# A change to a kernel

A Trainium2 kernel in raw Bass. Each change is traced through the code before it is run; then its result is given, and at the end why.

## The inputs

From the reference program:

~~~python
D_MODEL = 1024
BATCH = 1
SEQ = 256
DEPTH = 2
CTX_LEN = 256
GRID_W = 64
N_MIXERS = 2
N_HEADS = 16
N_KV_HEADS = 4
HEAD_DIM = D_MODEL // N_HEADS
KV_GROUP = N_HEADS // N_KV_HEADS
ROPE_PAIRS_PER_AXIS = HEAD_DIM // 4
ROPE_THETA = 10000.0
Q_BLOCK = 128
CONV_WIDTH = 31
CONV_PAD = CONV_WIDTH // 2
D_FF = (((8 * D_MODEL + 2) // 3 + 255) // 256) * 256
N_CONV_LAYERS = (DEPTH + N_MIXERS - 1) // N_MIXERS
N_ATTN_LAYERS = DEPTH // N_MIXERS
N_MOD = 6
EPS = 1e-6
HEAD_DIM_2 = 64
ROPE_DIMS = HEAD_DIM_2 // 4
ROPE_THETA_2 = 500000.0
CONV_W = 3
CONV_WIDTH_2 = 512
DIFF_HEADS = 4
DIFF_V_DIM = 2 * HEAD_DIM_2
NSA_HEADS = 8
NSA_GROUPS = 2
NSA_HPG = NSA_HEADS // NSA_GROUPS
CMP_BLOCK = 32
CMP_STRIDE = 16
SEL_BLOCK = 64
SEL_TOPK = 16
N_LOCAL_SEL = 2
WINDOW = 512
PHI_HIDDEN = 128
BRANCH_WIDTH = 512
N_BRANCHES = 3
D_FF_2 = 2816
ALPHA = (2 * DEPTH) ** 0.25
BETA = (8 * DEPTH) ** -0.25
LN_EPS = 1e-5
NEG = -1e30
BIG = 1e30
D_IN = sum(COL_SIZES)
def setup_inputs(seed=0):
    out = dict(first_inputs(seed))
    for name, value in second_inputs(seed + 1).items():
        if name != "x":
            out[name + "_2"] = value
    return out
def setup_inputs(seed=0):
    import zlib
    import numpy as np
    out = dict(_drawn_inputs(seed))
    spreads = {}
    factors = {'conv_b_pw1': 8.0,
     'conv_b_dw': 7.356,
     'conv_ln_b': 8.0,
     'conv_b_pw2': 6.771,
     'attn_q_g': 8.0,
     'attn_k_g': 8.0,
     'diff_subln_2': 8.0,
     'nsa_cmp_pos_2': 7.119,
     'ffn_conv_b_2': 6.073}
    for name, (base, spread) in spreads.items():
        noise = np.random.default_rng([zlib.crc32(name.encode()), seed]).standard_normal(out[name].shape)
        drawn = base * np.exp(spread * noise) if base else spread * noise
        out[name] = __import__('jax').numpy.asarray(drawn.astype(out[name].dtype))
    for name, factor in factors.items():
        out[name] = (out[name] * factor).astype(out[name].dtype)
    return out
~~~

## The kernel

This version passes the check below. Parts that the changes do not touch are left out, as marked.

~~~python
import numpy as np
from contextlib import ExitStack
import concourse.bass as bass
from concourse import mybir
F32 = mybir.dt.float32
F32R = mybir.dt.float32r
ACT = mybir.ActivationFunctionType
ALU = mybir.AluOpType
AX = mybir.AxisListType.X
D = 1024
T = 256
FT = 22
PIECE = 1024
NRAW = 7
NPIECE = 5
# ... lines 16 to 39 left out
def stream_blocks():
    b = []
    def group(tiles, k0=0, kt=8):
        for k in range(k0, k0 + kt):
            b.extend(("w", name, idx, k * 128, c0, 128, 128) for name, idx, c0 in tiles)
    def run(tiles, first, k0=0, kt=8, then=()):
        group(tiles[:first], k0, kt)
        mod(*then)
        for t in tiles[first:]:
            group([t], k0, kt)
    def cols(name, idx, c0, n, width):
        b.extend(("w", name, idx, k * 128, c0, n, width) for k in range(8))
    def mod(*names):
        for name in names:
            for g in mod_groups(name):
                b.extend(("raw", "w_mod", (g // 12,), k * 128, g % 12 * 512, 512, 512) for k in range(8))
    def ffn(up, down, l, parts, then=()):
        j0 = 0
        for n in parts:
            run([(name, (l,), c0 + j * 128) for j in range(j0, j0 + n) for name, c0 in up], FIRST, then=() if j0 else then)
            run([(down, (l,), m * 128) for m in range(8)], FIRST, j0, n)
            j0 += n
    w13 = (("ffn_w1", 0), ("ffn_w3", 0))
    pw1 = [("conv_w_pw1", (0,), (o + j) * 128) for j in range(8) for o in (8, 0)]
    mod("S0")
    group(pw1[:FIRST], 0, 4)
    mod("S1")
    group(pw1[:FIRST], 4, 4)
    for t in pw1[FIRST:]:
# ... lines 69 to 78 stand in the diff
    for l in range(2):
        def z(*tiles, first=1):
            run([("w_in_2", (l,), c0) for c0 in tiles], first)
        z(*[o + 128 * m for m in range(4) for o in (2048, 1536)], first=FIRST)
        cols("w_in_2", (l,), 2560, 512, 512)
        z(*[128 * m for m in (28, 29, 30, 32)])
        for k in range(8):
            b.append(("vvg", "w_in_2", (l,), k * 128, 0, 280, 512))
        for kv in range(2):
            for k in range(16):
                b.append(("raw", "nsa_phi_w1_2", (l, kv), k * 128, 0, 128, 128))
# ... lines 90 to 100 left out
    out, at = [], 0
# ... lines 102 to 109 left out
    off, at = {}, 0
# ... lines 111 to 125 left out
    off, at = {}, 0
# ... lines 127 to 136 left out
    def sig(self, name, *points):
        if name not in self.sems:
            self.sems[name] = self.make(name)
        self.value[name] = self.value.get(name, 0) + 1
        for p in points:
            assert not self.final or self.point[p] == (name, self.value[name]), p
            assert self.final or p not in self.point, p
            self.point[p] = (name, self.value[name])
        return self.sems[name]
    def on(self, *point):
        if not self.final:
            return None, 0
        name, v = self.point[point]
        return self.sems[name], v
# ... lines 151 to 154 left out
        self.e, self.got = e, {}
    def wait_ge(self, s, v):
        if s is not None and v > self.got.get(id(s), 0):
            self.e.wait_ge(s, v)
            self.got[id(s)] = v
# ... lines 160 to 165 left out
class Slots:
    def __init__(self, ev):
        self.ev, self.bufs, self.turn, self.held, self.until, self.before = ev, {}, {}, {}, {}, {}
# ... lines 169 to 171 left out
    def take(self, stage, name, key, *until):
        if not self.ev.final:
            kind, ids, aps = self.bufs[stage, name]
# ... lines 175 to 188 left out
    def at(self, key):
        if key not in self.until:
            return next(iter(self.until.values()))[1]
        return self.until[key][1]
def build(nc, wstream, vecs_d, const_d, xin, out):
# ... lines 194 to 206 left out
    with ctx:
# ... lines 208 to 212 left out
        X = sb("X", [128, 2, 8, T])
# ... lines 214 to 218 left out
        MOD = sb("MOD", [128, 2, 48, 2])
# ... lines 220 to 225 left out
        def overlay(*specs):
            held = [nc.sbuf_tensor(name, shape, dt) for name, shape, dt in specs]
            got = [h.__enter__() for h in held]
# ... lines 229 to 233 left out
        K1h, K1l, V1 = overlay(("K1h", [128, 4, 512], F32R), ("K1l", [128, 4, 512], F32R), ("V1", [128, 4, 4, 64], F32))
# ... lines 235 to 237 left out
        FH = [overlay((f"fh{l}", [128, 16, T], F32R), (f"fl{l}", [128, 16, T], F32R)) for l in range(2)]
        banks = [ctx.enter_context(nc.psum_tensor(f"pb{i}", [128, 512], F32)) for i in range(8)]
        ev = Events(lambda name: ctx.enter_context(nc.semaphore(name)))
        sig, on, now = ev.sig, ev.on, ev.now
# ... lines 242 to 247 left out
        slots = Slots(ev)
# ... lines 249 to 255 left out
        slots.place(-2, "pst", "bank", [7], [banks[7][:, :]])
# ... lines 257 to 262 left out
        def scratch(stage, **rings):
            for name, ids in rings.items():
                slots.place(stage, name, "tmp", ids, [tmpb[:, i, :] for i in ids])
        scratch(1, row=[0], sq=[1, 2, 3], acc=[4], t=[5, 6, 7], s=[8, 9, 10])
        scratch(1.02, part=[4, 5, 6, 7])
        scratch(1.06, ct=[5, 6, 7])
        scratch(1.1, sq=[1, 2, 3, 0], acc=[4], accb=[5], accc=[6], xz=[7, 10], root=[8, 9])
        scratch(1.2, rt=[1, 2, 3, 10], mt=[4, 5, 6, 7])
# ... lines 271 to 277 stand in the diff
            scratch(9 + 10 * l, r=[2, 3, 4, 5, 6, 7, 8, 9, 10])
            scratch(10 + 10 * l, r=[0, 1, 4], kb=[2, 3], p=[5, 6, 7], aT=[8, 9], dsq=[10])
            scratch(10.5 + 10 * l, ht=[2], gl=[3])
            scratch(11 + 10 * l, fa=[7, 8], cp=[9], cr=[10])
            scratch(11.5 + 10 * l, p=[0, 1, 2, 7], nT=[3, 4, 5, 6, 9, 10])
            scratch(12 + 10 * l, mg=[0, 1, 2], g2=[3, 4])
            scratch(13 + 10 * l, acc=[5], ds=[6], sq=[0, 1, 2, 3, 4], t=[7, 8, 9, 10])
            scratch(14 + 10 * l, cv=[0, 1, 2, 3, 4])
            scratch(15 + 10 * l, acc=[5], ds=[6], sq=[0, 1, 2, 3, 4], t=[7, 8, 9, 10])
# ... lines 287 to 293 left out
        def f32(ap):
            return ap.bitcast(F32)
        def H2(k):
# ... lines 297 to 329 left out
        tile_turn, turn_tag = {}, {}
        def reach(key, ahead):
            s = tile_turn[key]
            if ahead is None:
                return min(s + AHEAD, stretch_end[s])
            return min(s + ahead, len(split_of) - 1)
        def on_pool(s):
            tag = turn_tag.get(s, "")
            if s in [tile_turn[key] + 5 for key in (("wo2", 0, 7), ("wo2", 1, 7), ("down2", 0, 1, 7))]:
                return True
            if tag == "wo" and s <= tile_turn["q", 7] + 5:
                return False
# ... lines 342 to 348 stand in the diff
                return s % 3 == 2
            return False
        def sync(e):
            w = Seen(e)
            def load(dst, src, s):
                e.dma_start(dst, src).then_inc(s, 16)
            nv0, nc0 = voff["conv_b_pw1"], coff["ones"]
            load(VEC[:, 0:nv0], vecs_d[:, 0:nv0], s_vec)
            for p in range(npiece):
                if p >= NRAW:
                    if p - NRAW in israw:
                        w.wait_ge(*on("wdone", p - NRAW))
                    else:
                        w.wait_ge(*on("lo", p - NRAW))
# ... lines 363 to 374 left out
        def tensor(e):
# ... lines 376 to 380 left out
            def block(kind):
                raw_ = kind == "raw"
                p, o, width, last, got = queue[raw_][at[raw_]]
                at[raw_] += 1
                assert got == kind, (got, kind, at)
                return p, o, last
            def bank(ring, key, *until):
                for u in slots.take(part[0], ring, key, *until):
                    w.wait_ge(*u)
                return slots.at(key)
            def warm(dst, n):
# ... lines 392 to 398 stand in the diff
                    xh, xl = src(k)
                    held = []
                    for ti, key in enumerate(keys):
                        p, o, last = block("w")
                        hi, lo = (x[:, turn_of[p] % NPIECE, o:o + 128] for x in (whi, wlo))
# ... lines 404 to 421 stand in the diff
                    between(k)
            def lin(keys, kt, src, n, xon, until=None, between=lambda k: None, idle=0):
                got = [bank("pm", ("lin",) + key, *(until(key) if until else [("ev",) + key])) for key in keys]
                warm(got[0], idle)
                for k in range(kt):
                    for ti, key in enumerate(keys):
                        p, o, last = block("w")
                        hi, lo = (x[:, turn_of[p] % NPIECE, o:o + 128] for x in (whi, wlo))
                        turn_tag.setdefault(turn_of[p], key[0])
                        for key_ in keys:
                            tile_turn[key_] = turn_of[p]
                        xh, xl = src(k)
                        dst = got[ti][:, 0:n]
                        w.wait_ge(*on("lo", p))
                        for point in xon(k):
                            w.wait_ge(*on(*point))
                        e.matmul(dst, hi, xh, start=k == 0, stop=False)
                        e.matmul(dst, hi, xl, start=False, stop=False)
                        i = e.matmul(dst, lo, xh, start=False, stop=k == kt - 1)
                        points = ([("wdone", p)] if last else []) + ([("lin",) + key] if k == kt - 1 else [])
                        if points:
                            i.then_inc(sig("pe_lin", *points), 1)
                    between(k)
            def singles(keys, first, kt, src, n, high, low, between=lambda k: None, idle=0):
# ... lines 446 to 452 stand in the diff
                    hi, lo = (x[:, turn_of[p] % NPIECE, o:o + n] for x in (whi, wlo))
                    turn_tag.setdefault(turn_of[p], key)
                    tile_turn[key,] = turn_of[p]
                    xh, xl = src(k)
                    w.wait_ge(*on("lo", p))
                    for point in xon(k):
                        w.wait_ge(*on(*point))
                    for s in range(tiles):
                        xa, xb = xh[:, s * 128:(s + 1) * 128], xl[:, s * 128:(s + 1) * 128]
                        e.matmul(got[s][:, 0:n], xa, hi, start=k == 0, stop=False)
                        e.matmul(got[s][:, 0:n], xb, hi, start=False, stop=False)
                        i = e.matmul(got[s][:, 0:n], xa, lo, start=False, stop=k == 7)
# ... lines 465 to 470 stand in the diff
                    w.wait_ge(*on("sil"))
                    bank("pst" if name[0] == "T" or name == "S1" else "pm", ("mod", name), ("row", name))
                dst = slots.at(("mod", name))
                pieces = []
                for q in range(2):
                    pieces.append(block("raw")[0])
                    block("raw")
# ... lines 478 to 480 left out
                last = m == n - 1 and half == 1
                for c in range(4):
                    p = pieces[c // 2]
                    i = e.matmul(dst[32 * c:32 * c + 32, :], csz[:, 4 * half + c, o:o + 32],
                                 raw[:, p % NRAW, (c % 2) * 512:(c % 2 + 1) * 512], start=m == half == 0, stop=last)
# ... lines 486 to 590 left out
            def hx(S):
                return lambda k: [("xl", S, k)]
            def hh(S):
                return lambda k: [("xh", S, k)]
# ... lines 595 to 611 left out
            got = [bank("conv", ("conv", r), ("fin", 4 + r)) for r in range(4)]
# ... lines 613 to 675 left out
            def ffn(l, parts, n, S, Yk):
                src = H2 if n == 512 else H1
                j0 = 0
                for pi, cnt in enumerate(parts):
# ... lines 680 to 687 left out
                    lin_first(downs[:FIRST], *dargs[:3], lambda k: [("hidh", l, j0 + k)], dargs[3])
# ... lines 689 to 694 left out
                if l:
                    acc_sums(Yk, n)
            ffn(0, FFN0, 512, "n1", "y1")
            feed("A")
            bite(1)
            sums3("y1", "r1", lambda: bite(1))
            widen("y1", 512, ("rdone", "r1", 7))
# ... lines 702 to 709 stand in the diff
                b = bank("pt", ("spread", key), ("scaled", key))
                wide = slots.at(("wide", key))
                w.wait_ge(*on("wide", key))
# ... lines 713 to 723 stand in the diff
                if j == 0:
                    bank("pst", ("stat", "q"), ("root", "q"))
                b, t = slots.at(("stat", "q")), slots.at(("sq", ("q", j)))
                w.wait_ge(*on("sq", ("q", j)))
                for c in range(2):
# ... lines 729 to 740 stand in the diff
            feed("T0", "T1")
            bite(2)
            def a_scores(n0):
                for n in (n0, n0 + 1):
                    bank("pm", ("as", n), ("aexp", n))
                h, qt = pair_item(n0)
                w.wait_ge(*on("q1l", h // 2))
                g = h // 4
                w.wait_ge(*on("k1l", g // 2))
                w.wait_ge(*on("k1s", g // 2))
                for t in range(3):
                    for n in (n0, n0 + 1):
                        rows = slice(64 * (n % 2), 64 * (n % 2) + 64)
                        q = Q1(h // 2)[t == 1][rows, qt * 128:(qt + 1) * 128]
                        k = (K1l if t == 2 else K1h)[rows, 2 * (g // 2) + (n % 2 != g % 2), :]
# ... lines 756 to 765 left out
            def a_values(hp):
                b = bank("pm", ("ao", hp), ("otl", hp))
                w.wait_ge(*on("vh", 3))
                for n in range(4 * hp, 4 * hp + 4):
                    w.wait_ge(*on("pt", n))
# ... lines 771 to 804 left out
            for l in range(2):
                DQ, DK, DV, NQ, KD, VD, YCh, YCl = MIX[l]
                xon = (lambda k: [("xp", k)]) if l == 0 else (lambda k: [("lnl", 0, 2, k)])
# ... lines 808 to 816 left out
                def early(i):
# ... lines 818 to 821 left out
                    elif what[0] == "hidden":
                        b = bank("pst", ("hidrow", l), ("hidcopy", l))
                        for kv in range(2):
                            kb3 = slots.at(("kb", l, kv)).rearrange("p (l m) -> p l m", l=16)
                            w.wait_ge(*on("kbp", l, kv))
                            for half in range(2):
                                p, o, last = block("raw")
# ... lines 829 to 920 left out
                def c_turn(qt):
                    s3 = slots.at(("cp", l, qt))[:, 0:120].rearrange("p (h n) -> p h n", h=8)
                    w.wait_ge(*on("cn", l, qt))
                    for hh in range(2):
# ... lines 925 to 927 left out
                        i_.then_inc(sig("pe_cmp", ("ct", l, qt, hh)), 1)
# ... lines 929 to 988 left out
                for m in range(8):
                    zlin(("mz", m))
                    for br in range(3):
                        if br < 2:
                            src, xo = (lambda k, br=br: YA(4 * br + k)), (lambda k, br=br: [("yal", l, 4 * br + k)])
                        else:
                            src, xo = (lambda k: (YCh[:, k, :], YCl[:, k, :])), (lambda k: [("ycl", l, k)])
# ... lines 996 to 1031 left out
                for pi, cnt in enumerate(FFN1):
# ... lines 1033 to 1035 left out
                    src = lambda k: (FH[l][0][:, k, :], FH[l][1][:, k, :])
                    xh = lambda k: [("fh", l, j0 + k)]
# ... lines 1038 to 1044 left out
        def scalar(e):
# ... lines 1046 to 1048 left out
            def hi_to(key, ahead=None):
                for s in range(nxt[0], reach(key, ahead) + 1):
                    p = split_of[s]
                    w.wait_ge(*landed(p))
                    if s >= NPIECE:
                        w.wait_ge(*on("wdone", split_of[s - NPIECE]))
                    e.activation(whi[:, s % NPIECE, :], raw[:, p % NRAW, :], ACT.Copy).then_inc(sig("act_hi", ("hi", p)), 1)
                    nxt[0] = s + 1
# ... lines 1057 to 1063 left out
            def row(stage, name):
                t = buf(stage, "row", ("row", name), ("modtr", name))
                w.wait_ge(*on("modmm", name))
                e.activation(t, slots.at(("mod", name)), ACT.Copy).then_inc(sig("act_mod", ("row", name)), 1)
            def root(S, cols, until, eps="eps6"):
# ... lines 1069 to 1071 left out
                e.activation(t[:, 0:cols], slots.at(("stat", S))[:, 0:cols], ACT.Sqrt, bias=con(eps)).then_inc(
                    sig("act_root", ("root", S)), 1)
            def root4(S, n):
# ... lines 1075 to 1077 left out
                e.activation(t[:, 0:n // 4], slots.at(("stat", S))[:, 0:n // 4], ACT.Sqrt, bias=con("eps6")).then_inc(
                    sig("act_root", ("root", S)), 1)
            def acc_square(stage, S, k, src, shape=lambda t: t, last=7):
# ... lines 1081 to 1084 left out
                e.activation(shape(t), src, ACT.Square).then_inc(sig("act_sq", ("sq", S, k)), 1)
# ... lines 1086 to 1096 left out
            def root_y(stage, S, R):
# ... lines 1098 to 1100 left out
                e.activation(t[:, 0:128], slots.at(("stat", S))[:, 0:128], ACT.Sqrt, bias=con("eps6")).then_inc(
# ... lines 1102 to 1107 left out
            def x_square(R, k, n):
                t = buf(1 if n == 512 else 4, "sq", ("sq", R, k), ("sums", R) if k == 7 else ("xsum", R, k))
                w.wait_ge(*on("x", R, k))
                src = X[:, 0:2, k, :] if n == 512 else X[:, 0, k, :]
                e.activation(two(t) if n == 512 else t[:, 0:T], src, ACT.Square).then_inc(sig("act_sq", ("sq", R, k)), 1)
            def modulated(S, l, shift, segs, k):
                t = slots.at(("mt", S, k))
                w.wait_ge(*on("mod", l, 2 * shift + k // 4))
# ... lines 1116 to 1119 left out
                i.then_inc(sig("act_x", ("xh", S, k)), 1)
# ... lines 1121 to 1129 left out
            e.activation(XM[:, :], slots.at(("stat", "x0"))[:, 0:128], ACT.Copy).then_inc(sig("act_root", ("xm",)), 1)
# ... lines 1131 to 1162 left out
            e.activation(t[:, 0:128], slots.at(("stat", "cs"))[:, 0:128], ACT.Copy, scale=4.0).then_inc(
# ... lines 1164 to 1166 left out
            e.activation(t, slots.at(("spread", "cs")), ACT.Copy, scale=-1.0).then_inc(sig("act_ev", ("shift",)), 1)
# ... lines 1168 to 1179 left out
            e.activation(t[:, 256:384], slots.at(("stat", "cz"))[:, 0:128], ACT.Square).then_inc(sig("act_root", ("cm2",)), 1)
# ... lines 1181 to 1183 left out
            for k in range(8):
# ... lines 1185 to 1189 left out
                e.activation(H2(k)[0], t, ACT.Copy).then_inc(sig("act_x", ("xh", "cn", k)), 1)
# ... lines 1191 to 1219 left out
            def ffn(l, parts, n, Yk, stage):
                j0 = 0
                for pi, cnt in enumerate(parts):
                    def hidden(j):
# ... lines 1224 to 1226 left out
                        e.activation(hid(l, j - j0, n)[0], slots.at(("fs", l, j))[:, 0:n], ACT.Copy).then_inc(
# ... lines 1228 to 1245 left out
                    for m in range(8):
                        y = Y[:, m * 512:m * 512 + n]
                        hi_to(("down", l, pi, m))
                        if pi == 0:
                            w.wait_ge(*on("lin", "down", l, pi, m))
                            e.activation(y, slots.at(("lin", "down", l, pi, m))[:, 0:n], ACT.Copy).then_inc(
# ... lines 1252 to 1259 left out
                                z_square(stage, Yk, m, 3)
                    j0 += cnt
                    if pi < len(parts) - 1:
                        hi_to(("down", l, pi, 7), 5)
            ffn(0, FFN0, 512, "y1", 1.3)
            root_y(1.4, "y1", "r1")
            root_x(1.4, "y1", "r1")
# ... lines 1267 to 1272 stand in the diff
                w.wait_ge(*on("lin", *key))
                if key[0] == "k":
                    e.activation(t[:, 0:n], bk, ACT.Copy)
                else:
                    e.activation(t[:, 0:n], bk, ACT.Identity, scale=vec("attn_q_g"))
                t = buf(2, "hq", ("sq", key), ("sums", key))
                e.activation(t[:, 0:n], bk, ACT.Square).then_inc(sig("act_ev", ("ev",) + key, ("sq", key)), 1)
            def q_hi(j):
# ... lines 1281 to 1305 stand in the diff
            q_hi(6)
            q_hi(7)
            def lam_exp(l):
                o = lam_at[l]
                w.wait_ge(*on("lamsum", l))
                e.activation(SM[:, o + 4:o + 6], slots.at(("lamsum", l))[:, 0:2], ACT.Exp).then_inc(sig("act_lam", ("lamexp", l)), 1)
            def turned(P):
                for n in (2 * P - 3, 2 * P - 4) if 0 <= P - 2 < 16 else ():
# ... lines 1314 to 1317 left out
                    e.activation(probs(h)[:, :, qt * 128:(qt + 1) * 128],
                                 slots.at(("at", n)).rearrange("p (s q) -> p s q", s=4), ACT.Copy).then_inc(
                        sig("act_att", ("pt", n)), 1)
            for P in range(20):
# ... lines 1322 to 1331 left out
                if P > 3 and P % 2 == 0 and P < 20:
                    hp = P // 2 - 2
                    if hp < 8:
                        w.wait_ge(*on("ao", hp))
                        e.activation(Q1(hp)[0], slots.at(("ao", hp))[:, 0:T], ACT.Copy).then_inc(sig("act_o", ("oth", hp)), 1)
# ... lines 1337 to 1343 left out
            for m in range(8):
# ... lines 1345 to 1347 left out
                e.activation(y, slots.at(("lin", "wo", m))[:, 0:T], ACT.Copy).then_inc(sig("act_ev", ("ev", "wo", m)), 1)
# ... lines 1349 to 1357 left out
            for k in range(8):
                w.wait_ge(*on("x", "r3", k))
                e.activation(XS(k)[0], X[:, 0, k, :], ACT.Copy).then_inc(sig("act_x", ("xph", k)), 1)
            for l in range(2):
                DQ, DK, DV, NQ, KD, VD, YCh, YCl = MIX[l]
                st = 10 + 10 * l
                def copied(key, *until):
# ... lines 1365 to 1368 left out
                    e.activation(unrolled(l, key), slots.at(("lin", "z", l, key))[:, 0:T], ACT.Copy).then_inc(
# ... lines 1370 to 1376 left out
                for s in range(2):
                    w.wait_ge(*on("lin", dvn, s))
                    e.activation(DV[:, s, :], slots.at(("lin", dvn, s)), ACT.Copy).then_inc(sig("act_ev", ("dv", l, s)), 1)
                hi_to((dvn,), 5)
                def early(i):
# ... lines 1382 to 1397 left out
                    else:
                        t = buf(st + 0.5, "ht", ("hidt", l), ("hid", l))
                        w.wait_ge(*on("hidrow", l))
                        e.activation(t[:, 0:256], slots.at(("hidrow", l))[:, 0:256], ACT.Copy).then_inc(
# ... lines 1402 to 1409 left out
                def hidden_w2():
# ... lines 1411 to 1413 left out
                    e.activation(cmp_v, b[0:15, 64:192], ACT.Copy).then_inc(sig("act_cmp", ("cmpc", l)), 1)
                for n in range(11):
                    if n < len(EARLY) and EARLY[n][0] not in ("values", "hidden"):
                        hi_to(("z", l, EARLY[n]))
                    if 0 <= n - 2 < 8 and n % 2:
                        h = (n - 2) // 2
                        w.wait_ge(*on("do", l, h))
                        e.activation(DQ[:, h, :], slots.at(("do", l, h))[:, 0:T], ACT.Copy).then_inc(sig("act_o", ("doe", l, h)), 1)
# ... lines 1422 to 1440 left out
                    if 0 <= n - 1 < 8:
# ... lines 1442 to 1445 left out
                        e.activation(two(slots.at(("aT", l, h)))[:, 0:qt + 1, qt * 128:(qt + 1) * 128],
                                     slots.at(("dt", l, n - 1))[:, 0:128 * (qt + 1)].rearrange("p (s q) -> p s q", q=128),
                                     ACT.Copy).then_inc(sig("act_att", ("dte", l, n - 1)), 1)
                    if n == 4:
                        hi_to((f"val{l}",), 3)
                    if 0 <= n - 2 < 8 and n % 2:
                        h = (n - 2) // 2
                        w.wait_ge(*on("dsum", l, h))
                        e.activation(dvar[:, 2 * h:2 * h + 2], slots.at(("dst", l, h))[:, 0:2], ACT.Copy).then_inc(
                            sig("act_o", ("dvar", l, h)), 1)
                def late(i):
                    what = LATE[i]
                    if what[0] == "ya":
# ... lines 1459 to 1462 left out
                        e.activation(t[:, 0:T], slots.at(("lin", "ya", l, j, 0))[:, 0:T], ACT.Copy).then_inc(
# ... lines 1464 to 1472 left out
                def ya_hi(j):
                    w.wait_ge(*on("ev", "ya", l, j, 2))
                    e.activation(YA(j)[0], slots.at(("fa", l, j))[:, 0:T], ACT.Copy).then_inc(sig("act_hid", ("yah", l, j)), 1)
# ... lines 1476 to 1479 left out
                def c_out(qt):
                    for hh in range(2):
                        w.wait_ge(*on("ct", l, qt, hh))
                        e.activation(PC[:, hh * 4:hh * 4 + 4, qt * 128:(qt + 1) * 128],
                                     slots.at(("ct", l, qt, hh))[0:15, :].rearrange("p (h q) -> p h q", h=4),
                                     ACT.Copy).then_inc(sig("act_cmp", ("pc", l, qt, hh)), 1)
# ... lines 1486 to 1515 left out
                def yc_hi(hp):
                    w.wait_ge(*on("no", l, hp))
                    e.activation(YCh[:, hp, :], slots.at(("no", l, hp))[:, 0:T], ACT.Copy).then_inc(sig("act_hid", ("ych", l, hp)), 1)
                for P in range(9):
# ... lines 1520 to 1537 left out
                    if P > 4:
                        w.wait_ge(*on("dnorm", l, P - 5))
                        e.activation(YA(P - 1)[0], DQ[:, P - 5, :], ACT.Copy).then_inc(sig("act_hid", ("yah", l, P - 1)), 1)
                def merged(m):
                    w.wait_ge(*on("mg", l, m))
                    e.activation(Y[:, m * T:(m + 1) * T], slots.at(("mg", l, m))[:, 0:T], ACT.Copy, scale=0.5).then_inc(
                        sig("act_hid", ("mgc", l, m)), 1)
                def merged_hi(k):
                    w.wait_ge(*on("mgc", l, k))
                    w.wait_ge(*on("lin", "mz", l, 7))
                    e.activation(XS(k)[0], Y[:, k * T:(k + 1) * T], ACT.Copy).then_inc(sig("act_x", ("oh", l, k)), 1)
# ... lines 1549 to 1570 left out
                def centered(F, keys, then):
# ... lines 1572 to 1590 left out
                    if l == 1 and F == 2:
                        w.wait_ge(*on("dmean", l, F))
                        e.activation(slots.at(("macc", l, F))[:, 0:T], slots.at(("dmean", l, F))[:, 0:T], ACT.Copy).then_inc(
# ... lines 1594 to 1608 left out
                for pi, cnt in enumerate(FFN1):
# ... lines 1610 to 1613 left out
                    def fh(j):
# ... lines 1615 to 1617 left out
                        e.activation(FH[l][0][:, j - j0, :], slots.at(("cv", l, j))[:, T:2 * T], ACT.Copy).then_inc(
# ... lines 1619 to 1645 left out
        def vector(e):
            w = Seen(e)
            nxt = [0]
            def lo_to(key, ahead=None):
                for s in range(nxt[0], reach(key, ahead) + 1):
                    nxt[0] = s + 1
                    if on_pool(s):
                        continue
                    p = split_of[s]
                    i = s % NPIECE
                    w.wait_ge(*on("hi", p))
                    e.tensor_tensor(wlo[:, i, :], raw[:, p % NRAW, :], f32(whi[:, i, :]), ALU.subtract).then_inc(
                        sig("dve_lo", ("lo", p)), 1)
# ... lines 1659 to 1681 left out
            def mod_add(name):
# ... lines 1683 to 1686 left out
                dst = MOD[:, :, :, :].rearrange("p l a s -> p (l a) s").rearrange("p (g j) s -> p j g s", j=4)[:, :, at, :]
                w.wait_ge(*vec_in)
                w.wait_ge(*on("modtr", name))
                e.tensor_tensor(dst, new, bm, ALU.add).then_inc(
                    sig("dve_mod", ("mods", name), *[("mod", g // 12, g % 12) for g in mod_groups(name)]), 1)
            def mod_scale(l, slot, which, gi, plus, k0=0, k1=8):
                for g in range(k0 // 4, k1 // 4):
                    w.wait_ge(*on("mod", l, 2 * which + g))
# ... lines 1695 to 1699 left out
            def modulated(S, R, l, slot, shift, segs, meanwhile=lambda k: None):
# ... lines 1701 to 1703 left out
                def low(k):
                    t = slots.at(("mt", S, k))
                    w.wait_ge(*on("xh", S, k))
# ... lines 1707 to 1710 left out
                    i.then_inc(sig("dve_x", ("xl", S, k)), 1)
# ... lines 1712 to 1730 left out
            def residual(R, S, l, slot, segs, pool=True):
# ... lines 1732 to 1741 left out
                def low(k):
                    w.wait_ge(*on("xph", k))
                    e.tensor_tensor(XS(k)[1], X[:, 0, k, :], f32(XS(k)[0]), ALU.subtract).then_inc(sig("dve_x", ("xp", k)), 1)
# ... lines 1745 to 1780 left out
            def residual_norm(stage, R, S, l0, slot0, N, l1, slot1, shift, ready=None):
# ... lines 1782 to 1815 left out
                def low(k):
                    t = slots.at(("mt", N, k))
                    w.wait_ge(*on("xh", N, k))
# ... lines 1819 to 1822 left out
                    i.then_inc(sig("dve_x", ("xl", N, k)), 1)
# ... lines 1824 to 1923 left out
            e.tensor_tensor(t[:, 0:128], slots.at(("stat", "cv"))[:, 0:128], t[:, 256:384], ALU.subtract).then_inc(
# ... lines 1925 to 1929 left out
            def conv_lo(k):
                w.wait_ge(*on("xh", "cn", k))
                e.tensor_tensor(H2(k)[1], slots.at(("ct", k)), f32(H2(k)[0]), ALU.subtract).then_inc(sig("dve_x", ("xl", "cn", k)), 1)
            def conv_scaled(k):
# ... lines 1934 to 1939 left out
                e.tensor_tensor(t, t, slots.at(("spread", "cvm")), ALU.subtract).then_inc(sig("dve_x", ("ct", k)), 1)
# ... lines 1941 to 1959 left out
            def ffn(l, parts, n, Yk):
                j0 = 0
                for pi, cnt in enumerate(parts):
                    def low(j):
                        hi, lo = hid(l, j - j0, n)
                        w.wait_ge(*on("hidh", l, j))
                        e.tensor_tensor(lo, slots.at(("fs", l, j))[:, 0:n], f32(hi), ALU.subtract).then_inc(
# ... lines 1967 to 2009 left out
            def widen(key, n):
# ... lines 2011 to 2014 left out
                e.tensor_copy(t[:, 0:n].rearrange("p (c o) -> p c o", c=cols),
                              slots.at(("root", key))[:, 0:cols].rearrange("p (c o) -> p c o", o=1).broadcast_to((128, cols, 64))
                              ).then_inc(sig("dve_head", ("wide", key)), 1)
            def scaled(key, n, gain):
                t = slots.at(("hr", key))[:, 0:n]
                w.wait_ge(*on("sq", key))
                w.wait_ge(*on("spread", key))
                e.scalar_tensor_tensor(out=t, in0=t, scalar=vec(gain), in1=slots.at(("spread", key))[:, 0:n], op0=ALU.mult,
                                       op1=ALU.mult).then_inc(sig("dve_head", ("scaled", key)), 1)
            def rope(key, dst, src, cs, sn, turn, done):
                t = buf(0, "rt", ("rt", key), done)
                e.stream_shuffle(t, src, turn).then_inc(sig("dve_rope", ("turned", key)), 1)
                e.tensor_tensor(dst, src, con(cs), ALU.mult).then_inc(sig("dve_rope", ("rcos", key)), 1)
# ... lines 2028 to 2030 left out
                e.tensor_tensor(dst, dst, t, ALU.add).then_inc(sig("dve_rope", done), 1)
            def rope1(key):
                t = slots.at(("hr", key))[:, 0:T]
                if key[0] == "k":
                    w.wait_ge(*on("scaled", key))
                else:
                    w.wait_ge(*on("sq", key))
                rope(key, t, t, "cos1", "sin1", TURN1, ("roped", key))
            def q_lo(j):
# ... lines 2040 to 2067 stand in the diff
            w.wait_ge(*on("rec", "q"))
            e.tensor_scalar(q_root, q_root, SC, None, ALU.mult).then_inc(sig("dve_rec", ("scale", "q")), 1)
            rope1(("q", 7))
            q_lo(7)
            w.wait_ge(*on("scale", "q"))
            def lam_products(l):
                lv, dl = SM[:, lam_at[l]:lam_at[l] + 4], vec("diff_lambda_2", 4 * l, 4)
                e.tensor_tensor(lv[:, 0:1], dl[:, 0:1], dl[:, 1:2], ALU.mult)
                e.tensor_tensor(lv[:, 1:2], dl[:, 2:3], dl[:, 3:4], ALU.mult).then_inc(sig("dve_lam", ("lamprod", l)), 1)
            def lam_end(l):
                o = lam_at[l]
                w.wait_ge(*on("lamexp", l))
                e.tensor_tensor(SM[:, o + 6:o + 7], SM[:, o + 4:o + 5], SM[:, o + 5:o + 6], ALU.subtract).then_inc(
# ... lines 2081 to 2085 left out
            def o_lo(hp):
                w.wait_ge(*on("oth", hp))
                e.tensor_tensor(Q1(hp)[1], slots.at(("ao", hp))[:, 0:T], f32(Q1(hp)[0]), ALU.subtract).then_inc(
# ... lines 2089 to 2133 left out
            for l in range(2):
# ... lines 2135 to 2172 left out
                def early(i):
# ... lines 2174 to 2189 left out
                for n in range(11):
# ... lines 2191 to 2205 left out
                    if n < 8:
# ... lines 2207 to 2215 left out
                        e.scalar_tensor_tensor(out=p[:, 0:nk], in0=p[:, 0:nk], scalar=sm[:, 8:9], in1=p[:, 256:256 + nk],
                                               op0=ALU.mult, op1=ALU.subtract).then_inc(sig("dve_att", ("dn", l, n)), 1)
# ... lines 2218 to 2245 left out
                def ya_lo(j, src):
                    w.wait_ge(*on("yah", l, j))
                    e.tensor_tensor(YA(j)[1], src, f32(YA(j)[0]), ALU.subtract).then_inc(sig("dve_ya", ("yal", l, j)), 1)
# ... lines 2249 to 2254 left out
                def c_first(qt):
# ... lines 2256 to 2266 left out
                    e.tensor_tensor(s3, s3, rr[:, 0:8].rearrange("p (h o) -> p h o", o=1).broadcast_to((128, 8, 15)),
                                    ALU.subtract).then_inc(sig("dve_cmp", ("csub", l, qt)), 1)
# ... lines 2269 to 2316 left out
                def yc_lo(hp):
                    w.wait_ge(*on("ych", l, hp))
                    e.tensor_tensor(YCl[:, hp, :], slots.at(("no", l, hp))[:, 0:T], f32(YCh[:, hp, :]), ALU.subtract).then_inc(
# ... lines 2320 to 2346 left out
                def merged_lo(k):
                    w.wait_ge(*on("oh", l, k))
                    e.tensor_tensor(XS(k)[1], Y[:, k * T:(k + 1) * T], f32(XS(k)[0]), ALU.subtract).then_inc(
# ... lines 2350 to 2376 left out
                def centered(F, keys, then):
# ... lines 2378 to 2380 left out
                    def less(m):
                        points = [("cent", l, F, m)] + ([("less4", l, F)] if m == 3 else [])
                        e.tensor_tensor(ysl(m), ysl(m), s, ALU.subtract).then_inc(sig("dve_y", *points), 1)
# ... lines 2384 to 2439 left out
                    e.tensor_tensor(t[:, 0:n], q[:, 0:n], t[:, n:2 * n], ALU.subtract).then_inc(sig("dve_rec", ("cvar", l, F)), 1)
                    def lessd(k):
                        w.wait_ge(*(on("dcopy") if l == 1 and F == 2 else on("dmean", l, F)))
                        w.wait_ge(*on("csum", l, F, 7))
                        e.tensor_tensor(ysl(k), ysl(k), db, ALU.subtract).then_inc(sig("dve_y", ("lessd", l, F, k)), 1)
# ... lines 2445 to 2450 left out
                    last = l == 1 and F == 2
                    def low(k):
                        w.wait_ge(*on("lnh", l, F, k))
                        e.scalar_tensor_tensor(out=XS(k)[1], in0=slots.at(("lnt", l, F, k))[:, 0:T], scalar=vec(bn, l * 8 + k),
                                               in1=f32(XS(k)[0]), op0=ALU.add, op1=ALU.subtract).then_inc(
# ... lines 2456 to 2473 left out
                for pi, cnt in enumerate(FFN1):
# ... lines 2475 to 2479 left out
                    def low(j):
                        w.wait_ge(*on("fh", l, j))
                        e.tensor_tensor(FH[l][1][:, j - j0, :], slots.at(("cv", l, j))[:, T:2 * T], f32(FH[l][0][:, j - j0, :]),
                                        ALU.subtract).then_inc(sig("dve_hid", ("fl", l, j)), 1)
# ... lines 2484 to 2518 left out
        def gpsimd(e):
            w = Seen(e)
            nxt = [0]
            def lo_to(key, ahead=None):
                for s in range(nxt[0], reach(key, ahead) + 1):
                    nxt[0] = s + 1
                    if not on_pool(s):
                        continue
                    p = split_of[s]
                    i = s % NPIECE
                    w.wait_ge(*on("hi", p))
                    for c in range(0, PIECE, 256):
                        last = e.tensor_tensor(wlo[:, i, c:c + 256], raw[:, p % NRAW, c:c + 256], f32(whi[:, i, c:c + 256]),
                                               ALU.subtract)
                    last.then_inc(sig("pool_lo", ("lo", p)), 1)
# ... lines 2534 to 2579 left out
            for l in range(2):
# ... lines 2581 to 2594 left out
                def centered(F, keys):
# ... lines 2596 to 2609 left out
                    if l == 1 and F == 2:
                        w.wait_ge(*on("dcopy"))
                        w.wait_ge(*on("csum", l, F, 7))
                        for k in range(5, 8):
                            e.tensor_tensor(ysl(k), ysl(k), slots.at(("macc", l, F))[:, 0:T], ALU.subtract).then_inc(
# ... lines 2615 to 2627 left out
        for engine in (tensor, scalar, vector, gpsimd, sync):
# ... lines 2629 to 2704 left out
def stream_array(a):
    plan, total = stream_plan()
    w = np.zeros((total // PIECE, 128, PIECE), np.float32)
    for at, (kind, name, idx, r0, c0, n, width) in plan:
        dst = w[at // PIECE, :, at % PIECE:at % PIECE + n]
        src = np.asarray(a[name])[idx]
# ... lines 2711 to 2720 left out
def kernel(**inputs):
# ... lines 2722 to 2733 left out
    aps = [nc.dram_tensor(n, v.shape, F32, kind="ExternalInput").ap() for n, v in arrays.items()]
# ... lines 2735 to 2737 left out
    got = np.asarray(r.results[0]["out"])
    return np.ascontiguousarray(got.T)[None]
~~~

## The check

Each version is built for the chip and then run in the instruction-level simulator with its race detector on. The run must end, and the outputs must be finite and agree with the reference within bounds. A version can fail by a data race, a semaphore race, a deadlock, NaN or inf, wrong values, a read of memory that it has not written, or a refusal by the build. The simulator fills memory that was never written with NaN and refuses most reads of bytes that still belong to an earlier tile.

## Change 1, to the kernel above

~~~diff
--- before.py
+++ after.py
@@ -69,10 +69,13 @@
         group([t])
     run([("conv_w_pw2", (0,), m * 128) for m in range(8)], FIRST, then=["C", "N"])
     ffn(w13, "ffn_w2", 0, FFN0, ["F"])
-    run([("attn_wk", (0,), m * 128) for m in range(2)], 2)
+    wq = [("attn_wq", (0,), m * 128) for m in range(8)]
+    group([("attn_wk", (0,), m * 128) for m in range(2)] + wq[:2])
+    mod("A")
+    group(wq[2:3])
     cols("attn_wv", (0,), 0, 256, 256)
-    mod("A")
-    run([("attn_wq", (0,), m * 128) for m in range(8)], 1)
+    for t in wq[3:]:
+        group([t])
     mod("T0", "T1")
     run([("attn_wo", (0,), m * 128) for m in range(8)], FIRST)
     ffn(w13, "ffn_w2", 1, FFN1, ["G"])
@@ -271,7 +274,7 @@
         scratch(1.25, row=[0])
         scratch(1.3, sq=[1, 2, 3, 0], accb=[5], accc=[6], xz=[7, 4], s=[8, 9, 10])
         scratch(1.4, row=[0], root=[8, 9], rt=[1, 2, 3, 10], mt=[4, 5, 6, 7])
-        scratch(2, hr=[1, 2, 3, 4, 7, 8], hq=[9, 10], wide=[5, 6])
+        scratch(2, hr=[1, 2, 3, 4, 7, 8], hq=[9, 10, 0], wide=[5, 6])
         scratch(3, row=[0], p=[5, 6, 7, 8, 9, 10])
         scratch(4, row=[0], sq=[1, 2, 3], acc=[4], t=[5, 6, 7], s=[8, 9, 10])
         for l in range(2):
@@ -342,7 +345,7 @@
             if tag in ("wo", "wo2", "down2"):
                 return True
             if tag == "q":
-                return s % 3 != 2
+                return s % 3 != 2 and s != tile_turn["q", 2]
             if tag in ("z", "ya", "gate", "mz", "mb"):
                 return s % 3 == 0
             if tag == "up2":
@@ -392,7 +395,7 @@
                 w.wait_ge(*con_in)
                 for _ in range(n):
                     e.matmul(dst[:, 0:256], con("ident"), CON[:, coff["ident"]:coff["ident"] + 256], start=True, stop=True)
-            def lin_first(keys, kt, src, n, high, low, until=None, between=lambda k: None, idle=0):
+            def lin_first(keys, kt, src, n, high, low, until=None, between=lambda k: None, idle=0, short=()):
                 got = [bank("pm", ("lin",) + key, *(until(key) if until else [("ev",) + key])) for key in keys]
                 warm(got[0], idle)
                 for k in range(kt):
@@ -404,18 +407,19 @@
                         turn_tag.setdefault(turn_of[p], key[0])
                         for key_ in keys:
                             tile_turn[key_] = turn_of[p]
-                        held.append((p, last, hi))
-                        dst = got[ti][:, 0:n]
+                        c = T if key in short else n
+                        held.append((p, last, hi, c))
+                        dst = got[ti][:, 0:c]
                         w.wait_ge(*on("lo", p))
                         for point in high(k):
                             w.wait_ge(*on(*point))
-                        e.matmul(dst, hi, xh, start=k == 0, stop=False)
-                        e.matmul(dst, lo, xh, start=False, stop=False)
+                        e.matmul(dst, hi, xh[:, 0:c], start=k == 0, stop=False)
+                        e.matmul(dst, lo, xh[:, 0:c], start=False, stop=False)
                     for point in low(k):
                         w.wait_ge(*on(*point))
                     for ti, key in enumerate(keys):
-                        p, last, hi = held[ti]
-                        i = e.matmul(got[ti][:, 0:n], hi, xl, start=False, stop=k == kt - 1)
+                        p, last, hi, c = held[ti]
+                        i = e.matmul(got[ti][:, 0:c], hi, xl[:, 0:c], start=False, stop=k == kt - 1)
                         points = ([("wdone", p)] if last else []) + ([("lin",) + key] if k == kt - 1 else [])
                         if points:
                             i.then_inc(sig("pe_lin", *points), 1)
@@ -446,7 +450,7 @@
                 lin_first(keys[:first], kt, src, n, high, low, between=between, idle=idle)
                 for key in keys[first:]:
                     lin([key], kt, src, n, low)
-            def lin_tok(key, kind, n, tiles, src, xon, until):
+            def lin_tok(key, kind, n, tiles, src, xon, until, between=lambda k: None):
                 got = [bank("pm", ("lin", key, s), *until(s)) for s in range(tiles)]
                 for k in range(8):
                     p, o, last = block(kind)
@@ -465,6 +469,7 @@
                         points = ([("wdone", p)] if last and s == tiles - 1 else []) + ([("lin", key, s)] if k == 7 else [])
                         if points:
                             i.then_inc(sig("pe_lin", *points), 1)
+                    between(k)
             def mod_half(name, m, half):
                 n = MODS[name][1]
                 if m == half == 0:
@@ -702,8 +707,8 @@
             bite(1)
             mod_tr()
             widen("r1", 512, ("mt", "n2", 7))
-            def head_sums(key, n):
-                b = bank("pst", ("stat", key), ("root", key))
+            def head_sums(key, n, ring):
+                b = bank(ring, ("stat", key), ("root", key))
                 w.wait_ge(*on("sq", key))
                 sums(key, slots.at(("sq", key)), b, n, True, True, ("sums", key), "mean64", 2)
             def head_spread(key, n):
@@ -713,11 +718,10 @@
                 for c in range(n // 128):
                     i = e.matmul(b[:, c * 128:(c + 1) * 128], wide[:, c * 128:(c + 1) * 128], con("ident"), start=True, stop=True)
                 i.then_inc(sig("pe_stat", ("spread", key)), 1)
-            lin_first([("k", m) for m in range(2)], 8, H2, 512, hh("n2"), hx("n2"), idle=4)
-            lin_tok("v", "w", 256, 4, H2, hx("n2"), lambda s: [("vh", s)])
-            for m in range(2):
-                head_sums(("k", m), 512)
-            q_done = {}
+            def key_spreads(k):
+                if k == 1:
+                    for m in range(2):
+                        head_spread(("k", m), 512)
             def q_lin(j):
                 lin([("q", j)], 8, H1, T, hx("n2"))
             def q_sums(j):
@@ -729,12 +733,15 @@
                     i = e.matmul(b[:, 4 * j + 2 * c:4 * j + 2 * c + 2], t[:, c * 128:(c + 1) * 128], con("mean64")[:, 0:128:64],
                                  start=j == c == 0, stop=j == 7 and c == 1)
                 i.then_inc(sig("pe_stat", ("sums", ("q", j)), *([("sums", "q")] if j == 7 else [])), 1)
-            q_lin(0)
-            for m in range(2):
-                head_spread(("k", m), 512)
-            q_lin(1)
+            early = [("q", 0), ("q", 1)]
+            lin_first([("k", 0), ("k", 1)] + early, 8, H2, 512, hh("n2"), hx("n2"), idle=4, short=early)
+            q_lin(2)
+            head_sums(("k", 0), 512, "pst")
+            head_sums(("k", 1), 512, "pt")
+            lin_tok("v", "w", 256, 4, H2, hx("n2"), lambda s: [("ev", ("k", "k", "q", "q")[s], s % 2)], between=key_spreads)
             q_sums(0)
-            for j in range(2, 8):
+            q_sums(1)
+            for j in range(3, 8):
                 q_lin(j)
                 q_sums(j - 1)
             q_sums(7)
@@ -1267,6 +1274,8 @@
             row(1.4, "A")
             for k in range(8):
                 modulated("n2", 1, 0, 2, k)
+                if k in (1, 4, 6, 7):
+                    hi_to(("k", 0), (1, 4, 6, 7).index(k) + 1)
             def head(key, n):
                 t = buf(2, "hr", ("hr", key), ("k1l" if key[0] == "k" else "q1l", key[1]))
                 bk = slots.at(("lin",) + key)[:, 0:n]
@@ -1281,25 +1290,26 @@
                 w.wait_ge(*on("roped", ("q", j)))
                 w.wait_ge(*on("lin", "v", 3))
                 e.activation(Q1(j)[0], slots.at(("hr", ("q", j)))[:, 0:T], ACT.Copy).then_inc(sig("act_q", ("q1h", j)), 1)
-            hi_to(("k", 0))
             for m in range(2):
                 head(("k", m), 512)
-            hi_to(("v",), 3)
+            for j in range(2):
+                head(("q", j), T)
             for m in range(2):
                 root(("k", m), 8, ("wide", ("k", m)))
+            head(("q", 2), T)
+            hi_to(("k", 0), 6)
+            for m in range(2):
+                w.wait_ge(*on("roped", ("k", m)))
+                e.activation(K1h[:, 2 * m, :], slots.at(("hr", ("k", m))), ACT.Copy).then_inc(sig("act_q", ("k1h", m)), 1)
             for s in range(4):
                 b3 = slots.at(("lin", "v", s))[:, 0:256].rearrange("p (g d) -> p g d", g=4)
                 w.wait_ge(*on("lin", "v", s))
                 e.activation(V1[:, s, :, :], b3, ACT.Copy).then_inc(sig("act_v", ("vh", s)), 1)
-            for j in range(8):
+            q_hi(0)
+            for j in range(3, 8):
                 hi_to(("q", j))
                 head(("q", j), T)
-                if j == 2:
-                    for m in range(2):
-                        w.wait_ge(*on("roped", ("k", m)))
-                        e.activation(K1h[:, 2 * m, :], slots.at(("hr", ("k", m))), ACT.Copy).then_inc(sig("act_q", ("k1h", m)), 1)
-                if j >= 2:
-                    q_hi(j - 2)
+                q_hi(j - 2)
             w.wait_ge(*on("sums", "q"))
             e.activation(q_root, slots.at(("stat", "q"))[:, 0:32], ACT.Sqrt, bias=con("eps6")).then_inc(sig("act_root", ("root", "q")), 1)
             preload(ACT.Exp)
@@ -2040,28 +2050,26 @@
                 w.wait_ge(*on("q1h", j))
                 e.tensor_tensor(Q1(j)[1], slots.at(("hr", ("q", j)))[:, 0:T], f32(Q1(j)[0]), ALU.subtract).then_inc(
                     sig("dve_q", ("q1l", j)), 1)
-            lo_to(("k", 0))
-            lo_to(("v",), 3)
+            lo_to(("k", 0), 3)
             for m in range(2):
                 widen(("k", m), 512)
-            for j in range(8):
+            rope1(("q", 0))
+            for m in range(2):
+                scaled(("k", m), 512, "attn_k_g")
+            lo_to(("k", 0), 4)
+            for m in range(2):
+                rope1(("k", m))
+            lo_to(("k", 0), 6)
+            rope1(("q", 1))
+            for m in range(2):
+                w.wait_ge(*on("k1h", m))
+                e.tensor_tensor(K1l[:, 2 * m, :], slots.at(("hr", ("k", m))), f32(K1h[:, 2 * m, :]), ALU.subtract).then_inc(
+                    sig("dve_q", ("k1l", m)), 1)
+            q_lo(0)
+            for j in range(3, 8):
                 lo_to(("q", j))
-                if j == 0:
-                    for m in range(2):
-                        scaled(("k", m), 512, "attn_k_g")
-                elif j == 1:
-                    for m in range(2):
-                        rope1(("k", m))
-                elif j == 2:
-                    for m in range(2):
-                        w.wait_ge(*on("k1h", m))
-                        e.tensor_tensor(K1l[:, 2 * m, :], slots.at(("hr", ("k", m))), f32(K1h[:, 2 * m, :]), ALU.subtract).then_inc(
-                            sig("dve_q", ("k1l", m)), 1)
-                if j >= 2:
-                    rope1(("q", j - 2))
-                if j >= 2:
-                    q_lo(j - 2)
-            rope1(("q", 6))
+                rope1(("q", j - 1))
+                q_lo(j - 2)
             q_lo(6)
             w.wait_ge(*on("root", "q"))
             e.reciprocal(q_root, q_root).then_inc(sig("dve_rec", ("rec", "q")), 1)
~~~

### Trace

1. The diff, hunk by hunk.
- Stream: the order was k0,k1 (2 pieces), v (2), raw "A", q0..q7. It becomes k0,k1,q0,q1 interleaved (4 pieces), raw "A", q2 (1), v (2), q3..q7.
- Scratch stage 2: ring `hq` gains tmp slot 0.
- `on_pool`: q2's piece moves off the pool.
- `lin_first`: gains `short`, which narrows matmuls to T=256 columns for some keys.
- `lin_tok`: gains `between`.
- Tensor: `head_sums` takes a ring name; order becomes lin_first of four tiles, q2, k sums in `pst`/`pt`, v with spreads inside, q sums, q3..q7. The `until` of the v banks changes.
- Scalar: hi splits inside the n2 loop; heads, roots, K1h, V1 and q_hi are reordered.
- Vector: widen, scaled, rope, K1l and q_lo are reordered.

2. Stream against consumption. Each weight tile is 8·128 = 1024 columns, one piece. With s0 the turn of the first, lin_first eats s0..s0+3 (two k-rows per piece, 4·128 each), q2 eats s0+4, v (8·256) eats s0+5 and s0+6, and q3..q7 eat s0+7..s0+11. Tensor calls lin_first over k0,k1,q0,q1, then `q_lin(2)`, then lin_tok, then q3..q7. The weight queue order matches; raw "A" is a separate queue. It closes.

3. Scalar's hi splits. `tile_turn[key_] = turn_of[p]` runs for every key, so ("k",0) ends at s0+3. `hi_to(("k", 0), 1)` at k=1 reaches s0+4, which waits wdone(s0-1), the ffn's last piece. At k=4 s0+5 waits wdone(s0), rows 0,1. At k=6 s0+6 waits wdone(s0+1), rows 2,3. At k=7 s0+7 waits wdone(s0+2), rows 4,5. Each row has already been modulated by scalar.

4. Does wdone(s0) need a lo split that vector makes only after the n2 loop? The vector call is left out. Sync loads piece p after `on("lo", p - NRAW)`. Raw "A" starts 4 pieces after the first k piece in both versions; one mod group is 8·512 = 4 pieces, so its fourth piece waits for lo of the first k piece. Tensor's `mod_tr()` stands before lin_first, so in the earlier version lo(s0) already came before this point. That supports lo(s0) being available; the full chain for s0+1..s0+3 depends on omitted lines. No cycle is shown.

5. Tmp rings. `hr` has six slots: k0:1, k1:2, q0:3, q1:4, q2:7, q3:8, q4:1 (waits k1l 0), q5:2, q6:3 (q1l 0), q7:4 (q1l 1). Vector makes k1l and q_lo(0) before its j loop, and q_lo(1) at j=3, from q_hi(1) at scalar j=3. No cycle. `hq`: k0:9, k1:10, q0:0 (the row of "A", released by modtr, which precedes lin_first), q1:9 (waits sums k0), q2:10 (sums k1), q3:0 (sums q0). The sums of k follow q_lin(2), whose hi is made at scalar k=1 and lo by `lo_to(("k", 0), 3)`, which reaches s0+6. They close.

6. Statistics banks. `head_sums(("k", 0), 512, "pst")` is released by root k0; q's stat then takes `pst`. k1 takes `pt`; the spreads follow it on `pt`, and the reuse of its bank waits for root k1. Scalar issues the roots after head(q1), which needs sums k0 only. Vector's widen follows, and spreads run at v's k=1. No cycle.

7. `short`: q0 and q1 use `xh[:, 0:c]` for two products and `xl[:, 0:c]` for the third, all with c=256, and `head(("q", j), T)` reads 256 columns. The first product has start at k=0, and each key owns its bank. Legal and complete.

8. Once-each check. Vector ropes q0, k0, k1, q1, then q2..q6, then q7. q_lo is 0, then 1..5, 6, 7. q_hi is 0, 1..5, 6, 7. The V1 copies happen once. Nothing is missing.

9. The v banks. The line was `lambda s: [("vh", s)]` and is now `lambda s: [("ev", ("k", "k", "q", "q")[s], s % 2)]`. What does `until` mean? In `lin` the default is `[("ev",) + key]`, the tile's own evacuation; in mod it is `("row", name)`, the copy of that row; in `a_values` it is `("otl", hp)`, its last reader. So `until` names the point that frees the slot for the next holder, and `bank` waits on what `take` returns for the older holder. The last reader of v bank s is `e.activation(V1[:, s, :, :], b3, ACT.Copy)`, which signals ("vh", s). The new release points are evacuations of k0, k1, q0, q1, all complete before v is even copied out. The next holder therefore has no wait for the V1 copy.

10. Is another path ordering it? The `pm` allocations run k0,k1,q0,q1,q2,v0,v1,v2,v3,q3,q4,q5,q6,q7. The ring size is left out. With five banks: k0..q2 in 0..4, v0..v3 in 0..3, q3 in 4, q4 in 0, which is v0's. (With five, the new names are the banks' previous holders, as if `until` meant "wait for".) With four banks q3 itself lands on v0's. With six, q5 lands on v0's.

11. The order before q_lin(4). It waits lo(s0+8); `hi_to(("k", 0), 6)` makes hi up to s0+9 before the V1 copies, and vector's `lo_to(("k", 0), 6)` covers its share up to s0+9 before K1l; pool's share needs only hi. Tensor also does q_sums(0), q_sums(1), q_sums(2); those wait on sq q0..q2, all scalar instructions before the copies. So nothing makes q4's first matmul wait for ("vh", 0). Scalar's copies wait on roped k0,k1 first, so they can be late. q_sums(3) waits sq q3, which scalar issues after all four copies, so from q_lin(5) on the order exists. Six banks would thus hide the fault; four or five expose it.

12. With four or five banks a TensorE write with start=True meets a ScalarE read of the same bank and quadrants. The Trainium skill's PSUM page states that two engines on one bank and quadrant at once collide, and that the hardware does not arbitrate. The waits that would order them were removed with `("vh", s)`.

13. Weighing. The hi/lo chain and the scratch rings close as far as the printed lines go. The early release of the v banks is the one clear fault; it depends on the unseen ring size, where four or five banks expose it. The forecast is an unordered PSUM access between a q projection and the V1 copy, ahead of any wrong value in V.

Verdict before the run: it fails with a data race (chance of passing: 22 in 100).

### Result

The version failed with a data race.

~~~text
PsumBankConflict: PSUM bank conflict (core 0): PE WRITE(pb0) and the earlier Activation READ(pb0) both use PSUM bank 0, partitions 0-31, and nothing orders them: the earlier instruction is Activation instruction #339 and engine PE is only synchronized with Activation instructions through #335.
Prior Instruction I-1958 : ACT Activation wait:S[pe_lin]>=132 out=[dt.float32@V1_set:[[1024, 128], [1, 256]]] in=[dt.float32@pb0_set:[[512, 128], [1, 256]], 0, 1, 0] func=ActivationFunctionType.Copy  update:S[act_v]++1
Current Instruction I-13822 :  PE Matmult wait:S[dve_lo]>=98 out=[dt.float32@pb0_set:[[512, 128], [1, 256]]] in=[dt.float32r@Hh_set:[[4096, 128], [1, 256]], dt.float32r@whi_set+3072:[[5120, 128], [1, 128]]] start_tensor_calc=True stop_tensor_calc=False tile_size=(128, 128) tile_position=(0, 0) 
~~~

## Trying a fix

Step 9 found it: the `until` of `lin_tok` no longer names ("vh", s). Activation #339, I-1958, copies pb0 into V1; I-13822 on PE writes pb0 behind dve_lo>=98, synchronized with Activation only through #335. Restoring ("vh", s) supplies the missing release of every v bank.

~~~diff
--- before.py
+++ after.py
@@ -739,5 +739,5 @@
             head_sums(("k", 0), 512, "pst")
             head_sums(("k", 1), 512, "pt")
-            lin_tok("v", "w", 256, 4, H2, hx("n2"), lambda s: [("ev", ("k", "k", "q", "q")[s], s % 2)], between=key_spreads)
+            lin_tok("v", "w", 256, 4, H2, hx("n2"), lambda s: [("vh", s)], between=key_spreads)
             q_sums(0)
             q_sums(1)
~~~

Each later holder of a v bank now waits for its V1 copy. The new wait could deadlock only if a copy needed a q tile behind it. The copies need `lin_tok` and the roped k tiles, whose spreads run inside `lin_tok`, before q3; the printed chain closes. Left-out pool calls, the K1h overlay and later stages could still hide a second fault, but the reordered rings close as far as printed, so a pass is likely. Chance of passing: 87 in 100.

The patched version passed the check.

The pass confirms that `("vh", s)` was the missing release and that the wait closes no cycle in the simulator; the patched version was not run on a chip. The patch cures the fault and keeps every other hunk. It gives up only the overlap of a later holder's first write with the V1 copy. No other printed place shows the slip.

## Why change 1 failed

A bank's release point must come from its last reader or from something ordered after it, unless another path orders the next holder's first write after that read. The code uses `until` as such a release point in `lin`, `mod_half` and `a_values`. Before the change, `("vh", s)` protected the v banks. On a chip (not run), the Trainium skill's PSUM page says such overlap raises an error and colliding reads mostly get wrong data; a matmul that lands first also overwrites v.

The trace in hindsight. Steps 9 to 11 decided it and hold: `until` is a release point, `("vh", s)` was the last reader, and with five banks q4's first matmul lacks an order. Rechecked: with five banks v0 is allocation 5 and q4 allocation 10, counted from 0, both bank 0; q4 uses piece s0+8, matching slot 3 if s0 is a multiple of 5. The ring size in step 10 was left open; the message fits five banks and rules out the harmless six. Step 4 rested on left-out lines. The patched version keeps every other hunk, so the doubts of steps 4 to 6 (lo chain, `hr`, `hq`, `pst`, `pt`) closed in the simulator.

To carry over. When a change reorders PSUM tiles and edits their release points, check that each tile's release points are signalled by its own last reader or by something ordered after it. If they are not, the reuse is safe only where another path orders the next holder's first write after that last read.
